# A change to a kernel

A Trainium2 kernel in raw Bass. Each change is traced through the code before it is run; then its result is given, and at the end why.

## The inputs

From the reference program:

~~~python
D_MODEL = 1024
BATCH = 1
SEQ = 1024
DEPTH = 1
GRID_W = 64
CTX_LEN = 256
N_MOD = 6
D_MIX = D_MODEL
D_REC = D_MIX // 2
REC_HEADS = 8
REC_HEAD_DIM = D_REC // REC_HEADS
CONV_W = 4
LRU_C = 8.0
D_POOL = D_MIX // 4
POOL_WINDOWS = (2, 4, 8, 16)
POOL_GROUP = D_POOL // len(POOL_WINDOWS)
D_FOUR = D_MIX - D_REC - D_POOL
FOUR_HEADS = 4
FOUR_HEAD_DIM = D_FOUR // FOUR_HEADS
D_IN = 2 * D_REC + D_POOL + D_FOUR
N_GROUPS = 4
EXPERTS_PER_GROUP = 4
N_EXPERTS = N_GROUPS * EXPERTS_PER_GROUP
TOP_K_EXPERT = 2
D_EXPERT = 512
EPS = 1e-6
kernel_name = 'hybrid_rglru_pool_fourier_hmoe_dit'
~~~

The reference program's inputs, by name, type and shape:

~~~text
x: float32 [1, 1024, 1024]
c: float32 [1, 1024]
ctx: float32 [1, 256, 1024]
c_ctx: float32 [1024]
mod_w: float32 [1, 1024, 6144]
mod_b: float32 [1, 6144]
norm_mix_g: float32 [1, 1024]
norm_ffn_g: float32 [1, 1024]
w_in: float32 [1, 1024, 1536]
conv_w: float32 [1, 4, 512]
conv_b: float32 [1, 512]
rec_gate_a_w: float32 [1, 2, 8, 64, 64]
rec_gate_a_b: float32 [1, 2, 512]
rec_gate_x_w: float32 [1, 2, 8, 64, 64]
rec_gate_x_b: float32 [1, 2, 512]
rec_lambda: float32 [1, 2, 512]
pool_w: float32 [1, 4, 64, 64]
pool_scale: float32 [1, 256]
fourier_w: float32 [1, 4, 64, 64]
w_out: float32 [1, 1024, 1024]
router_group_w: float32 [1, 1024, 4]
router_group_b: float32 [1, 4]
router_expert_w: float32 [1, 1024, 16]
router_expert_b: float32 [1, 16]
expert_w_gate: float32 [1, 16, 1024, 512]
expert_w_up: float32 [1, 16, 1024, 512]
expert_w_down: float32 [1, 16, 512, 1024]
final_norm_g: float32 [1024]
~~~

## The kernel

This version passes the check below. Parts that the changes do not touch are left out, as marked.

~~~python
from contextlib import ExitStack
import numpy as np
import concourse.bass as bass
from concourse import mybir
F32 = mybir.dt.float32
F32R = mybir.dt.float32r
BF16 = mybir.dt.bfloat16
I32 = mybir.dt.int32
ALU = mybir.AluOpType
ACT = mybir.ActivationFunctionType
AX = mybir.AxisListType
P = 128
D = 1024
KD = D // P
SEQ = 1024
NT = SEQ // P
CTX = 256
NC_ = CTX // P
ROWS, COLS = 16, 64
D_REC, D_POOL, D_FOUR = 512, 256, 256
D_IN = 2 * D_REC + D_POOL + D_FOUR
NI = D_REC // P
TOT = CTX + SEQ
HALF = 512
GRID_PAD = 8
NE, NG, EPG = 16, 4, 4
DE = 512
KE = DE // P
EPS = 1e-6
GELU_C = float(np.sqrt(2.0 / np.pi))
MAXT = SEQ * 2 // P + NE
TAB = MAXT + 2
NFLD = 5
CO = {}
# ... lines 35 to 40 left out
NCONST = _at
PV = {}
# ... lines 43 to 47 left out
NPV = _at
def constants():
    c = np.zeros((P, NCONST), np.float32)
    def put(name, value):
        c[:, CO[name][0]:CO[name][1]] = value
# ... lines 53 to 81 left out
def build(nc, x, c, ctx, c_ctx, mod_w, mod_b, norm_mix_g, norm_ffn_g, w_in, conv_w, conv_b, gate_a_w, gate_a_b,
          gate_x_w, gate_x_b, lam, pool_w, pool_scale, fourier_w, w_out, rg_w, rg_b, re_w, re_b, wg, wu, wd,
          final_g, consts, dft, out):
    xn_d = nc.dram_tensor("normed_rows", [SEQ, D], F32).ap()
    x1_d = nc.dram_tensor("mixed_rows", [SEQ, D], F32).ap()
    y_d = nc.dram_tensor("expert_rows", [MAXT, P, D], F32).ap()
    es = ExitStack()
    with es:
# ... lines 90 to 92 left out
        def at(name, shape, dt, off):
            size = int(np.prod(shape[1:])) * (2 if dt == BF16 else 4)
            assert base + off + size <= end, (name, base + off + size - end)
            free_at[0] = max(free_at[0], off + size)
            return nc.alloc_sbuf_tensor_at(name, list(shape), dt, offset=base + off)
        cursor = [0]
        def keep(name, shape, dt=F32):
            off = cursor[0]
            size = int(np.prod(shape[1:])) * (2 if dt == BF16 else 4)
            cursor[0] += (size + 31) // 32 * 32
            return at(name, shape, dt, off)
        def sem(name):
            return es.enter_context(nc.semaphore(name))
        bank = [es.enter_context(nc.psum_tensor(f"bank{i}", [P, HALF], F32)) for i in range(8)]
# ... lines 107 to 115 left out
        stat = keep("stat", [P, 64])
        LG = keep("LG", [P, NT, NG + NE])
# ... lines 118 to 121 left out
        PHASE = cursor[0]
        def K(name):
            return cst[:, CO[name][0]:CO[name][1]]
        ident, ones = K("ident"), K("ones")
        def V(name, i=None):
            a, b = PV[name]
            return pv[:, a:b] if i is None else pv[:, a + i:a + i + 1]
# ... lines 129 to 140 left out
        macc = at("macc", [P, D], F32, o); o += 4096
        rec0 = o
        RH = [at(f"RH{d}", [P, TOT], F32, o + 5120 * d) for d in range(2)]
        IH = [at(f"IH{d}", [P, TOT], F32, o + 10240 + 5120 * d) for d in range(2)]
        AA = [at(f"AA{d}", [P, TOT], F32, o + 20480 + 5120 * d) for d in range(2)]
        Q = at("Q", [P, TOT], F32, o + 30720); o += 35840
        U = [at(f"U{d}", [P, TOT], F32, o + 5120 * d) for d in range(2)]; o += 10240
        ZPL = TOT + 6
# ... lines 149 to 161 left out
        wfb = at("wfb", [P, 2, P], F32, o); o += 1024
        csw = at("csw", [P, 2, 256], F32, PHASE + 32768 + 6 * 4096)
        wpb = at("wpb", [P, 2, P], F32, o); o += 1024
        lamw = at("lamw", [P, 6, 2 * NI], F32, o); o += 192
        hb_ = at("hb_", [P, 4, NI], F32, o); o += 64
        NX = 3
# ... lines 168 to 170 left out
        h2 = at("h2", [P, KD, P], F32, rec0 + 28672)
        o = PHASE
        WP = at("WP", [P, KE, 2, 3 * D], F32R, o); o += KE * 2 * 3 * D * 4
        raw = at("raw", [P, KE, 3 * D], F32, o); o += KE * 3 * D * 4
# ... lines 175 to 180 left out
        RK = at("RK", [P, NE, NT], F32, o); o += 512
        rkt = at("rkt", [P, NT], F32, o); o += 32
        RV = at("RV", [P, NE, NT, NFLD], BF16, o); o += 1280
# ... lines 184 to 188 left out
        R_ = {}
# ... lines 190 to 194 left out
            v_ = rs[:, ra:ra + size]
            if n_ == "rem":
                v_ = v_.rearrange("p (e t) -> p e t", t=NT)
            elif len(sh_) == 1:
                v_ = v_.rearrange("p (t a) -> p t a", a=4)
            elif len(sh_) == 2:
                v_ = v_.rearrange("p (t a b) -> p t a b", a=4, b=4)
            R_[n_] = v_
            ra += size
        NF = 4
        fa = [at(f"fa{n}", [P, D], F32, PHASE + 4096 * n) for n in range(NF)]
        fb = [at(f"fb{n}", [P, D], F32, PHASE + 16384 + 4096 * n) for n in range(NF)]
        fj = [at(f"fj{n}", [P, D], F32, PHASE + 32768 + 4096 * n) for n in range(2)]
        fx = at("fx", [P, NT, D], F32, PHASE + 98304)
        gfin = at("gfin", [P, D], F32, PHASE + 98304 + 32768)
        s_cst = sem("consts_in")
        s_prow = sem("param_rows_in")
        s_x = sem("x_in")
        s_rw = sem("router_in")
        s_bd = sem("blockdiag_in")
        s_gb2 = sem("mix_gate_bias_in")
        s_gb5 = sem("ffn_gate_bias_in")
# ... lines 217 to 245 left out
        s_y = sem("recurrent_done")
        s_gp = sem("gelu_poly")
        s_gth = sem("gelu_tanh")
        s_gel = sem("gelu_ready")
# ... lines 250 to 259 left out
        s_macc = sem("mod_summed")
        s_m25 = sem("mod_product")
        s_mrow = sem("mod_ready")
        s_mix = sem("mix_ready")
        s_mixu = sem("mix_taken")
# ... lines 265 to 306 left out
        s_held = sem("pool_held")
        s_end = sem("experts_finished")
        s_zp = sem("conv_pads_zeroed")
        s_tri = sem("bf16_constants")
        s_tpa = sem("h_ready_scalar")
        s_tpv = sem("h_ready_vector")
        s_hgu = sem("gate_up_hi")
        s_hdn = sem("down_hi")
        s_pch = sem("prepare_chain")
        s_fg = [sem(f"expert_rows_in{n}") for n in range(NF)]
        s_gb3 = sem("shift_bias_in")
        s_gb4 = sem("scale_bias_in")
        s_gff = sem("ffn_gain_in")
        s_fl = [sem(f"sums_in{n}") for n in range(NF)]
        s_fx1 = sem("final_sum")
        s_fs = sem("final_square")
        s_fm = sem("final_mean")
        s_fr = sem("final_root")
        s_fo = sem("final_row")
        s_out = [sem(f"out_stored{n}") for n in range(NF)]
        COLT = [("x", 0), ("g", 0), ("p", 0), ("x", 1), ("g", 1), ("p", 1), ("x", 2), ("g", 2), ("x", 3), ("g", 3),
                ("f", 0), ("f", 1)]
        OFF = {"x": 0, "g": D_REC, "p": 2 * D_REC, "f": 2 * D_REC + D_POOL}
        GATES_AFTER = {("p", 0): 0, ("p", 1): 1, ("g", 2): 2, ("g", 3): 3}
        UNITS = [(ct, part) for ct in COLT for part in ((("c",) if ct[0] == "x" else ()) + (0, 1))]
        UNIT = {u: n for n, u in enumerate(UNITS)}
        GPARTS = [(CTX, HALF), (CTX + HALF, HALF), (0, CTX)]
        GUNITS = [(i, d, g, q) for i in range(NI) for d in range(2) for g in range(2) for q in range(3)]
        NMC = 6 * D // 256
        MORD = (0, 1, 2, 5, 3, 4)
        MCH = D // 256
        block = es.enter_context(nc.Block())
        @block.sync
        def _(sp):
# ... lines 341 to 353 left out
            def load_mod(n):
                if 2 <= n < 2 * MCH + 2:
                    sp.wait_ge(s_modu, n - 1)
                if n >= 2 * MCH + 2:
                    sp.wait_ge(s_modv, n - 1 - 2 * MCH)
                a = MORD[n // MCH] * D + n % MCH * 256
                sp.dma_start(mring[:, n % 2], mv[:, :, a:a + 256]).then_inc(s_mod[n % 2], 16)
# ... lines 361 to 368 left out
            def load_win(n):
                if n >= 3:
                    sp.wait_ge(s_z, UNIT[(COLT[n - 3], 1)] + 1)
                a = OFF[COLT[n][0]] + COLT[n][1] * P
                sp.dma_start(wring[:, n % 3], wv[:, :, a:a + P]).then_inc(s_win[n % 3], 16)
# ... lines 374 to 376 left out
            for d in range(2):
                for g, w in enumerate((gate_a_w, gate_x_w)):
                    for h in range(2):
                        sp.dma_start(bdg[64 * h:64 * h + 64, 2 * d + g, :, 64 * h:64 * h + 64],
# ... lines 381 to 434 left out
            def load_gate_up(e, j):
                for g, w in enumerate((wg, wu)):
                    a = w[0, e] if isinstance(e, int) else w[0, e].rearrange("a k n -> (a k) n")
                    sp.dma_start(raw[:, j, g * D:(g + 1) * D].rearrange("p (k n) -> p k n", n=HALF),
                                 a[2 * P * j:2 * P * (j + 1), :].rearrange("(k p) n -> p k n", p=P)).then_inc(s_rgu[j], 16)
            def load_down(e, j):
                a = wd[0, e] if isinstance(e, int) else wd[0, e].rearrange("a h n -> (a h) n")
                sp.dma_start(raw[:, j, 2 * D:], a[j * P:(j + 1) * P, :]).then_inc(s_rdn[j], 16)
# ... lines 443 to 445 left out
            for n in range(2):
                sp.wait_ge(s_xnd[n], 16 * (NT // 2))
            sp.wait_ge(s_mrow, 8)
            for j in range(KE):
                load_gate_up(0, j)
# ... lines 451 to 458 left out
                    load_down(bass.ds(e, 1), j)
            for j in range(KE):
                sp.wait_ge(s_logu[j], NE)
                sp.wait_ge(s_lod[j], NE)
            for h in range(2):
                sp.dma_start(fx[:, 4 * h:4 * h + 4], x1v[:, 4 * h:4 * h + 4]).then_inc(s_fl[h], 16)
            sp.dma_start(gfin[:], final_g.partition_broadcast(P)).then_inc(s_gf, 16)
            ov = out[0].rearrange("(t p) d -> p t d", p=P)
            for t in range(NT):
                n = t % NF
                sp.wait_ge(s_fo, t + 1)
                sp.dma_start(ov[:, t], fb[n][:]).then_inc(s_out[n], 16)
            for n in range(NF):
                sp.wait_ge(s_out[n], 16 * (NT // NF))
        @block.gpsimd
        def _(pool):
            pool.memset(g5[:], 0.0).then_inc(s_zero, 1)
            pool.memset(held[:], 0.0).then_inc(s_held, 1)
            pool.memset(zpad[:], 0.0).then_inc(s_zp, 1)
            pool.memset(bdg[:], 0.0).then_inc(s_bd0, 1)
            pool.memset(wfb[:], 0.0).then_inc(s_bd0, 1)
            pool.memset(wpb[:], 0.0).then_inc(s_bd0, 1)
            pool.wait_ge(s_cst, 16)
            pool.tensor_copy(tri_b[:], K("tri")).then_inc(s_tri, 1)
            pool.tensor_copy(ones_b[:], ones).then_inc(s_tri, 1)
            chain = [0]
            def link(ins):
                chain[0] += 1
                ins.then_inc(s_pc, 1)
                pool.wait_ge(s_pc, chain[0])
            def add(o_, a_, b_):
                return pool.tensor_tensor(o_, a_, b_, ALU.add)
# ... lines 491 to 523 left out
            def hold(n):
                pool.wait_ge(s_held, n + 1)
                pool.tensor_tensor(held[:], held[:], held[:], ALU.mult).then_inc(s_held, 1)
            def split_down(e1, j):
                pool.wait_ge(s_hdn, 4 * e1 + j + 1)
                pool.tensor_tensor(WP[:, j, 1, 2 * D:], raw[:, j, 2 * D:], WP[:, j, 0, 2 * D:].bitcast(F32),
                                   ALU.subtract).then_inc(s_lod[j], 1)
            def gather(q):
                pool.wait_ge(s_ids, q + 1)
                if not isinstance(q, int):
                    hold(q - 2)
                pool.indirect_dma_start(out=xg[:], out_offset=None, in_=xn_d,
                                        in_offset=bass.IndirectOffsetOnAxis(ap=idg[:, 0:1], axis=0)).then_inc(s_xg, 16)
            for n in range(2):
# ... lines 538 to 543 left out
            W = pool.value_load(tab[0:1, 3, 0:1], min_val=NE, max_val=MAXT)
            with pool.Fori(0, MAXT // 2) as it:
                with pool.If(2 * it < W):
                    for par in range(2):
                        s = 2 * it + par
                        L = pool.value_load(tab[0:1, 2, bass.ds(s, 1)], min_val=0, max_val=1)
# ... lines 550 to 554 left out
                                split_down(E1, j)
            Wl = pool.value_load(tab[0:1, 3, 1:2], min_val=NE, max_val=MAXT)
            for n in range(2):
                pool.wait_ge(s_ys[n], 8 * Wl + 16)
            pool.wait_ge(s_xg, 16 * Wl + 32)
            hold(Wl)
            pool.memset(stat[:, 63:64], 0.0).then_inc(s_end, 1)
            y_rows = y_d.rearrange("s p d -> (s p) d")
            for t in range(NT):
                n = t % NF
                if t >= NF:
                    pool.wait_ge(s_out[n], 16 * (t // NF))
                for a, buf in enumerate((fa, fb)):
                    pool.indirect_dma_start(out=buf[n][:], out_offset=None, in_=y_rows,
                                            in_offset=bass.IndirectOffsetOnAxis(ap=pos[:, a, t:t + 1], axis=0))\
                        .then_inc(s_fg[n], 16)
        @block.tensor
        def _(pe):
            pe.wait_ge(s_cst, 16)
            pe.wait_ge(s_prow, 16 * len(PV))
            pe.transpose(bank[7][:, 0:NPV], prow[0:NPV, :], ident[0:NPV, 0:NPV]).then_inc(s_pvp, 1)
            pe.wait_ge(s_silu, 1)
            for n in range(2 * MCH):
                pe.wait_ge(s_mod[n % 2], 16 * (n // 2 + 1))
                for h in range(2):
# ... lines 580 to 600 left out
            for m in range(2):
                for q, name in enumerate(("cos64", "sin64")):
                    mm = pe.matmul(bank[7][:, (2 * m + q) * P:(2 * m + q + 1) * P], K(name), wfb[:, m, :],
                                   start=True, stop=True)
            mm.then_inc(s_csw, 1)
            pe.wait_ge(s_tpa, 12)
            pe.wait_ge(s_tpv, 12)
            def z_tile(n):
                ct = COLT[n]
                pe.wait_ge(s_win[n % 3], 16 * (n // 3 + 1))
                for part in ((("c",) if ct[0] == "x" else ()) + (0, 1)):
                    u = UNIT[(ct, part)]
                    if u >= 4:
                        pe.wait_ge(s_zu, u - 3)
                    o_ = bank[u % 4][:, 0:CTX] if part == "c" else bank[u % 4][:]
                    for k in range(KD):
                        src = hTc[:, k, :] if part == "c" else hT[:, k, part * HALF:(part + 1) * HALF]
                        mm = pe.matmul(o_, wring[:, n % 3, k, :], src, start=k == 0, stop=k == KD - 1)
                    mm.then_inc(s_z, 1)
                    last = mm
                return last
            def gates(i):
                pe.wait_ge(s_conv, i + 1)
                for d in range(2):
                    for g in range(2):
                        for q, (a, w) in enumerate(GPARTS):
                            n = GUNITS.index((i, d, g, q))
                            if n >= 3:
                                pe.wait_ge(s_gu, n - 2)
                            pe.matmul(bank[4 + n % 3][:, 0:w], bdg[:, 2 * d + g, i, :], U[i % 2][:, a:a + w],
                                      start=True, stop=True).then_inc(s_g, 1)
            def mod_product(m):
                i = MORD.index(m) - 2
                pe.wait_ge(s_macc, i + 1)
                for h in range(2):
                    if i + h:
                        pe.wait_ge(s_mrow, 2 * i + h)
                    pe.matmul(bank[7][:], ones, macc[:, h * HALF:(h + 1) * HALF], start=True,
                              stop=True).then_inc(s_m25, 1)
            MOD_AFTER = {5: 2, 7: 5, 9: 3, 11: 4}
            pe.wait_ge(s_cswc, 1)
            for n, ct in enumerate(COLT):
                z_tile(n)
                if ct in GATES_AFTER:
                    gates(GATES_AFTER[ct])
                if n in MOD_AFTER:
                    mod_product(MOD_AFTER[n])
            NU = len(UNITS)
            pe.wait_ge(s_zu, NU)
            pe.wait_ge(s_pd, 2)
            for i in range(NT):
                u = NU + i
                pe.wait_ge(s_zu, u - 3)
                for m, zf in enumerate((zf0, zf1)):
                    mm = pe.matmul(bank[u % 4][:, m * 256:(m + 1) * 256], zf[:, i * P:(i + 1) * P], csw[:, m, :],
                                   start=True, stop=True)
                mm.then_inc(s_z, 1)
            pe.wait_ge(s_mrow, 8)
            pe.wait_ge(s_gu, len(GUNITS))
            for m in range(2):
                for h in range(2):
                    q = 2 * m + h
                    if q >= 2:
                        pe.wait_ge(s_py, q - 1)
                    pe.matmul(bank[6 + q % 2][:], wpb[:, m, :], yT[:, 4 + m, h * HALF:(h + 1) * HALF], start=True,
                              stop=True).then_inc(s_pm, 1)
            pe.wait_ge(s_zu, NU + NT)
            for k in range(NT):
# ... lines 669 to 679 left out
            def out_proj(t):
                for h in range(2):
                    u = 2 * t + h
                    if u >= 4:
                        pe.wait_ge(s_mixu, u - 3)
                    for k in range(KD):
                        mm = pe.matmul(bank[u % 4][:], yT[:, k, t * P:(t + 1) * P],
                                       wout_sb[:, k, h * HALF:(h + 1) * HALF], start=k == 0, stop=k == KD - 1)
                    mm.then_inc(s_mix, 1)
            def turn(t):
                pe.wait_ge(s_xn, t + 1)
                if t >= 1:
                    pe.wait_ge(s_h2, t)
                for k in range(KD):
                    mm = pe.transpose(bank[4 + k // 4][:, (k % 4) * P:(k % 4 + 1) * P], xs[t % 2][:, k * P:(k + 1) * P],
                                      ident)
                mm.then_inc(s_t2, 1)
            def logits(t):
                pe.wait_ge(s_h2, t + 1)
                if t >= 1:
                    pe.wait_ge(s_lg, t)
                for k in range(KD):
                    mm = pe.matmul(bank[6][:, 0:NG + NE], h2[:, k, :], rw[:, k, :], start=k == 0, stop=k == KD - 1)
                mm.then_inc(s_lgp, 1)
# ... lines 704 to 721 left out
            def slot_numbers(q, E1, first=False):
                pe.wait_ge(s_oh, q + 1)
                if not first or q:
                    pe.wait_ge(s_idf, q)
                for i in range(NT):
                    mm = pe.matmul(bank[2][:, 0:NFLD], oh[:, i, :],
                                   RV[:, E1, i, :] if isinstance(E1, int) else
                                   RV[:, bass.ds(E1, 1), i, :].rearrange("p a n -> p (a n)"),
                                   start=i == 0, stop=i == NT - 1)
                mm.then_inc(s_idx, 1)
            def turn_rows(q, r):
                if r == 0:
                    pe.wait_ge(s_xg, 16 * q + 16)
                for k in range(4):
                    kk = 4 * r + k
                    mm = pe.transpose(bank[(3, 6)[r]][:, k * P:(k + 1) * P], xg[:, kk * P:(kk + 1) * P], ident)
                mm.then_inc(s_xgt, 1)
# ... lines 739 to 752 left out
            def turn_hidden(s, h):
                pe.wait_ge(s_hid, 2 * s + h + 1)
                for j in range(2 * h, 2 * h + 2):
                    mm = pe.transpose(bank[(7, 0)[h]][:, j * P:(j + 1) * P], sg[:, j * P:(j + 1) * P], ident)
                mm.then_inc(s_hT, 1)
# ... lines 758 to 772 left out
            W = pe.value_load(tab[0:1, 3, 0:1], min_val=NE, max_val=MAXT)
# ... lines 774 to 776 left out
            with pe.Fori(0, MAXT // 2) as it:
                with pe.If(2 * it < W):
                    for par in range(2):
                        s = 2 * it + par
                        E = pe.value_load(tab[0:1, 0, bass.ds(s, 1)], min_val=0, max_val=NE - 1)
# ... lines 782 to 795 left out
        def _(act):
            A_ = act.activation
# ... lines 798 to 802 left out
            for t in range(NT + NC_):
                src = ctxt[:, t] if t < NC_ else xt[:, t - NC_]
                if t >= 2:
                    act.wait_ge(s_ss, t - 1)
                A_(AA[t % 2][:, 0:D], src, ACT.Square, accum_out=stat[:, t:t + 1]).then_inc(s_ss, 1)
            act.wait_ge(s_ms, 1)
            A_(stat[:, 0:10], stat[:, 0:10], ACT.Sqrt).then_inc(s_sq, 1)
            def h_unit(n):
                part = n // KD
                k = n % KD
                g = 1 if part == 0 else 0
                dst = hTc[:, k, :] if part == 0 else hT[:, k, (part - 1) * HALF:part * HALF]
                return k, g, dst, bank[n % 4][:, 0:CTX if part == 0 else HALF]
# ... lines 816 to 838 left out
            def take_g(i):
                if i >= 2:
                    act.wait_ge(s_y, i - 1)
                if i >= 1:
                    act.wait_ge(s_gel, i)
                for part in (0, 1):
                    u = UNIT[(("g", i), part)]
                    act.wait_ge(s_z, u + 1)
                    A_(gz[i % 2][:, part * HALF:(part + 1) * HALF], bank[u % 4][:], ACT.Copy)
                    A_(gt[:, part * HALF:(part + 1) * HALF], bank[u % 4][:], ACT.Square).then_inc(s_zu, 1)
            def gelu_tanh(i):
                act.wait_ge(s_gp, i + 1)
                A_(gt[:], gt[:], ACT.Tanh, scale=GELU_C).then_inc(s_gth, 1)
            def take_p(m):
                for part in (0, 1):
                    u = UNIT[(("p", m), part)]
                    act.wait_ge(s_z, u + 1)
                    A_(yT[:, 4 + m, part * HALF:(part + 1) * HALF], bank[u % 4][:], ACT.Copy).then_inc(s_zu, 1)
            def take_f(m):
                if m == 0:
                    act.wait_ge(s_m25, 8)
                else:
                    act.wait_ge(s_conv, NI)
                for part in (0, 1):
                    u = UNIT[(("f", m), part)]
                    act.wait_ge(s_z, u + 1)
                    A_((zf0, zf1)[m][:, part * HALF:(part + 1) * HALF], bank[u % 4][:], ACT.Copy).then_inc(s_zu, 1)
# ... lines 866 to 882 left out
            def rec_root(i):
                for d in range(2):
                    act.wait_ge(s_rm, 2 * i + d + 1)
                    A_(RH[d][:], RH[d][:], ACT.Sqrt, scale=0.25).then_inc(s_rr, 1)
# ... lines 887 to 910 left out
            NU = len(UNITS)
# ... lines 912 to 922 left out
            for t in range(NT):
                act.wait_ge(s_x1, t + 1)
                A_(xm[t % 2][:], xr[t % NX][:], ACT.Square, accum_out=stat[:, 10 + t:11 + t]).then_inc(s_ss2, 1)
                act.wait_ge(s_ms2, t + 1)
                A_(stat[:, 18 + t:19 + t], stat[:, 10 + t:11 + t], ACT.Sqrt).then_inc(s_rt2, 1)
                act.wait_ge(s_t2, t + 1)
                if t >= 1:
# ... lines 930 to 937 left out
            def hi_gate_up(e1, j):
                act.wait_ge(s_rgu[j], 32 * e1 + 32)
                A_(WP[:, j, 0, 0:2 * D], raw[:, j, 0:2 * D], ACT.Copy).then_inc(s_hgu, 1)
            def hi_down(e1, j):
                act.wait_ge(s_rdn[j], 16 * e1 + 16)
                A_(WP[:, j, 0, 2 * D:], raw[:, j, 2 * D:], ACT.Copy).then_inc(s_hdn, 1)
            def hi_rows(q, p2, r):
                act.wait_ge(s_xgt, 2 * q + r + 1)
                A_(xp[:, p2, 0, 4 * r:4 * r + 4, :], bank[(3, 6)[r]][:].rearrange("p (k n) -> p k n", n=P),
                   ACT.Copy).then_inc(s_xgh, 1)
# ... lines 948 to 956 left out
            W = act.value_load(tab[0:1, 3, 0:1], min_val=NE, max_val=MAXT)
            with act.Fori(0, MAXT // 2) as it:
                with act.If(2 * it < W):
                    for par in range(2):
                        s = 2 * it + par
                        L = act.value_load(tab[0:1, 2, bass.ds(s, 1)], min_val=0, max_val=1)
# ... lines 963 to 985 left out
            for t in range(NT):
                act.wait_ge(s_fx1, t + 1)
                if t >= 2:
                    act.wait_ge(s_fs, t - 1)
                A_(fj[t % 2][:], fx[:, t], ACT.Square, accum_out=stat[:, 28 + t:29 + t]).then_inc(s_fs, 1)
                act.wait_ge(s_fm, t + 1)
                A_(stat[:, 36 + t:37 + t], stat[:, 28 + t:29 + t], ACT.Sqrt).then_inc(s_fr, 1)
        @block.vector
        def _(dve):
            chain = [0]
            def link(ins):
                chain[0] += 1
                ins.then_inc(s_dv, 1)
                dve.wait_ge(s_dv, chain[0])
# ... lines 1000 to 1004 left out
            link(tt(lamw[:, 0], lamw[:, 2], lamv, ALU.max))
            ts(lamw[:, 2], lamw[:, 2], 0.0, None, ALU.max).then_inc(s_lam, 1)
            for d in range(2):
                ts(hb_[:, 2 * d], V("ba")[:, d * NI:(d + 1) * NI], 0.5, None, ALU.mult)
                ts(hb_[:, 2 * d + 1], V("bx")[:, d * NI:(d + 1) * NI], 0.5, None, ALU.mult)
            link(dve.memset(stat[:], 0.0))
            dve.memset(stat[:, 62:63], 0.0).then_inc(s_pv, 1)
            dve.wait_ge(s_sil, 1)
            sc_ = silu_c[:].rearrange("p a k -> p (a k)")
            link(stt(out=sc_, in0=sc_, scalar=1.0, in1=pv[:, 0:2 * KD], op0=ALU.add, op1=ALU.mult))
            ts(sc_, sc_, 0.5, None, ALU.mult).then_inc(s_silu, 1)
            dve.wait_ge(s_lame, 1)
            e_, s2_, p_, s_ = lamw[:, 1], lamw[:, 3], lamw[:, 4], lamw[:, 5]
# ... lines 1018 to 1027 left out
            ts(s_, p_, -4.0, None, ALU.mult)
            ts(p_, p_, 4.0, None, ALU.mult).then_inc(s_lamc, 1)
            dve.wait_ge(s_ss, NT + NC_)
            ts(stat[:, 0:10], stat[:, 0:10], 1.0 / D, EPS, ALU.mult, ALU.add).then_inc(s_ms, 1)
            dve.wait_ge(s_sq, 1)
            link(dve.reciprocal(stat[:, 0:10], stat[:, 0:10]))
            for t in range(NT + NC_):
                src = ctxt[:, t] if t < NC_ else xt[:, t - NC_]
                ts(src, src, stat[:, t:t + 1], None, ALU.mult).then_inc(s_xs, 1)
            dve.wait_ge(s_modu, 2 * MCH)
            m01 = bank[6][:, 0:4 * KD].rearrange("p (j g) -> p j g", g=2)
# ... lines 1039 to 1044 left out
            for n in range(1, 3 * KD, 2):
# ... lines 1046 to 1049 left out
                ts(dst, bank[n % 4][:, 0:CTX if part == 0 else HALF], sc_mix[:, k, g:g + 1], sh_mix[:, k, g:g + 1],
                   ALU.mult, ALU.add).then_inc(s_tpv, 1)
            def conv(i):
                dve.wait_ge(s_zu, UNIT[(("x", i), 1)] + 1)
                for a, b, w in ((0, 0, CTX), (CTX, CTX + 3, SEQ)):
                    u = U[i % 2][:, a:a + w]
                    for tap in (0, 1, 3):
                        ins = stt(out=u, in0=zpad[:, b + tap:b + tap + w], scalar=V("convw", tap * NI + i), in1=u,
                                  op0=ALU.mult, op1=ALU.add)
                        if tap != 3:
                            link(ins)
                ins.then_inc(s_conv, 1)
            def gelu_poly(i):
                dve.wait_ge(s_zu, UNIT[(("g", i), 1)] + 1)
                link(ts(gt[:], gt[:], 0.044715, 1.0, ALU.mult, ALU.add))
                tt(gt[:], gt[:], gz[i % 2][:], ALU.mult).then_inc(s_gp, 1)
            def gelu_end(i):
                dve.wait_ge(s_gth, i + 1)
                stt(out=gz[i % 2][:], in0=gt[:], scalar=1.0, in1=gz[i % 2][:], op0=ALU.add,
                    op1=ALU.mult).then_inc(s_gel, 1)
            def rec_input(i):
                for d in range(2):
                    dve.wait_ge(s_ra, 2 * i + d + 1)
                    stt(out=IH[d][:], in0=IH[d][:], scalar=1.0, in1=U[i % 2][:], op0=ALU.add, op1=ALU.mult)
                    if d:
                        dve.wait_ge(s_rm, 2 * i + 1)
                    link(tt(Q[:], AA[d][:], AA[d][:], ALU.mult))
                    stt(out=RH[d][:], in0=Q[:], scalar=1.0, in1=RH[d][:], op0=ALU.add, op1=ALU.mult).then_inc(s_rm, 1)
            def rec_scan(i):
                for d in range(2):
                    dve.wait_ge(s_rr, 2 * i + d + 1)
                    link(tt(IH[d][:], IH[d][:], RH[d][:], ALU.mult))
                    if d == 0:
                        link(dve.tensor_tensor_scan(RH[0][:], AA[0][:], IH[0][:], 0.0, ALU.mult, ALU.add))
                    else:
                        r = lambda b_, lo, hi: b_[:, lo:hi][:, ::-1]
                        link(dve.tensor_tensor_scan(r(RH[1], 0, CTX), r(AA[1], 0, CTX), r(IH[1], 0, CTX), 0.0,
                                                    ALU.mult, ALU.add))
                        link(dve.tensor_tensor_scan(r(RH[1], CTX, TOT), r(AA[1], CTX, TOT), r(IH[1], CTX, TOT),
                                                    RH[1][:, 0:1], ALU.mult, ALU.add))
                link(tt(RH[0][:, CTX:], RH[0][:, CTX:], RH[1][:, CTX:], ALU.add))
                stt(out=yT[:, i, :], in0=gz[i % 2][:], scalar=0.5, in1=RH[0][:, CTX:], op0=ALU.mult,
                    op1=ALU.mult).then_inc(s_y, 1)
            def mod_sums(m):
                for q in range(MCH):
                    n = MORD.index(m) * MCH + q
                    dve.wait_ge(s_mod[n % 2], 16 * (n // 2 + 1))
                    dst = macc[:, q * 256:(q + 1) * 256]
                    for k in range(KD):
                        ck = silu_c[:, 0, k:k + 1]
                        if k == 0:
                            link(ts(dst, mring[:, n % 2, k, :], ck, None, ALU.mult))
                        else:
                            ins = stt(out=dst, in0=mring[:, n % 2, k, :], scalar=ck, in1=dst, op0=ALU.mult,
                                      op1=ALU.add)
                            if k < KD - 1:
                                link(ins)
                    ins.then_inc(s_modv, 1)
                    dve.wait_ge(s_modv, n + 1 - 2 * MCH)
                dve.memset(stat[:, 62:63], 0.0).then_inc(s_macc, 1)
            def mod_end(m):
                i = MORD.index(m) - 2
                g = {2: g2, 5: g5, 3: shr, 4: scr}[m]
                dve.wait_ge({2: s_gb2, 5: s_gb5, 3: s_gb3, 4: s_gb4}[m], 16)
                for h in range(2):
                    dve.wait_ge(s_m25, 2 * i + h + 1)
                    tt(g[:, h * HALF:(h + 1) * HALF], g[:, h * HALF:(h + 1) * HALF], bank[7][:],
                       ALU.add).then_inc(s_mrow, 1)
                if m == 4:
                    dve.wait_ge(s_mrow, 8)
                    dve.wait_ge(s_gff, 16)
                    link(stt(out=scr[:], in0=scr[:], scalar=1.0, in1=gff[:], op0=ALU.add, op1=ALU.mult))
            conv(0)
            gelu_poly(0)
            mod_sums(2)
            gelu_end(0)
            rec_input(0)
            conv(1)
            rec_scan(0)
            gelu_poly(1)
            mod_end(2)
            mod_sums(5)
            gelu_end(1)
            rec_input(1)
            conv(2)
            rec_scan(1)
            gelu_poly(2)
            mod_end(5)
            mod_sums(3)
            gelu_end(2)
            rec_input(2)
            conv(3)
            rec_scan(2)
            gelu_poly(3)
            mod_end(3)
            mod_sums(4)
            gelu_end(3)
            rec_input(3)
            rec_scan(3)
            mod_end(4)
            for m in range(2):
                dve.wait_ge(s_fc, m + 1)
                cs = (gt, Q)[m]
                tt(yT[:, 6 + m, 0:HALF], cs[:, 0:HALF], bank[2 + m][:], ALU.add)
                tt(yT[:, 6 + m, HALF + 1:SEQ][:, ::-1], cs[:, 1:HALF], bank[2 + m][:, 1:HALF], ALU.subtract)
                dve.tensor_copy(yT[:, 6 + m, HALF:HALF + 1], bank[4 + m][:, 0:1]).then_inc(s_fy, 1)
            for t in range(NT + 1):
                if t < NT:
                    xb, tmp = xr[t % NX], xm[t % 2]
# ... lines 1159 to 1165 left out
                    dve.wait_ge(s_ss2, t + 1)
                    ts(stat[:, 10 + t:11 + t], stat[:, 10 + t:11 + t], 1.0 / D, EPS, ALU.mult,
                       ALU.add).then_inc(s_ms2, 1)
                    dve.wait_ge(s_rt2, t + 1)
                    link(dve.reciprocal(stat[:, 18 + t:19 + t], stat[:, 18 + t:19 + t]))
                    if t >= 2:
                        dve.wait_ge(s_xnd[t % 2], 16 * (t // 2))
                        dve.wait_ge(s_t2, t - 1)
                    link(stt(out=xs[t % 2][:], in0=xb[:], scalar=stat[:, 18 + t:19 + t], in1=scr[:], op0=ALU.mult,
                             op1=ALU.mult))
                    tt(xs[t % 2][:], xs[t % 2][:], shr[:], ALU.add).then_inc(s_xn, 1)
# ... lines 1177 to 1184 left out
            def b4(a):
                return a.unsqueeze(2).to_broadcast([P, NT, 4])
            def first_max(src, mx, hot, key, km):
                link(dve.tensor_reduce(mx, src, AX.X, ALU.max))
                link(tt(key, src, b4(mx), ALU.is_equal))
                link(tt(key, key, f4, ALU.mult))
                link(dve.tensor_reduce(km, key, AX.X, ALU.max))
                link(tt(hot, key, b4(km), ALU.is_equal))
# ... lines 1193 to 1196 left out
            first_max(R_["les"], R_["m1"], R_["oh1"], R_["key"], R_["km"])
            link(stt(out=R_["les"], in0=R_["oh1"], scalar=-3e38, in1=R_["les"], op0=ALU.mult, op1=ALU.add))
            first_max(R_["les"], R_["m2"], R_["oh2"], R_["key"], R_["km"])
            tt(R_["ex"], R_["m2"], R_["m1"], ALU.subtract).then_inc(s_e1, 1)
            dve.wait_ge(s_e2, 1)
            link(dve.tensor_reduce(R_["pg"], R_["d"], AX.X, ALU.add))
            dve.wait_ge(s_e2, 2)
            link(ts(R_["w1"], R_["ex"], 1.0, None, ALU.add))
            link(tt(R_["w1"], R_["w1"], R_["pg"], ALU.mult))
            link(ts(R_["w1"], R_["w1"], 2.0, None, ALU.mult))
# ... lines 1207 to 1243 left out
            link(dve.tensor_tensor_scan(inc, K("ones")[:, 0:NE], nt_, 0.0, ALU.mult, ALU.add))
# ... lines 1245 to 1278 left out
            def lo_gate_up(e1, j):
                dve.wait_ge(s_hgu, 4 * e1 + j + 1)
                tt(WP[:, j, 1, 0:2 * D], raw[:, j, 0:2 * D], WP[:, j, 0, 0:2 * D].bitcast(F32),
                   ALU.subtract).then_inc(s_logu[j], 1)
            NLINK = 2
            def plink(q, ins, k):
                ins.then_inc(s_pch, 1)
                dve.wait_ge(s_pch, NLINK * q + k)
            def prepare_slots(q, E1, T1):
                rk1 = RK[:, E1, :] if isinstance(E1, int) else RK[:, bass.ds(E1, 1), :].rearrange("p a n -> p (a n)")
                s0 = K("slot0")[:, 0:1] if isinstance(T1, int) else K("slot0")[:, bass.ds(T1, 1)]
                plink(q, ts(rkt[:], rk1, s0, None, ALU.subtract), 1)
                if not isinstance(q, int) or q:
                    dve.wait_ge(s_idx, q)
                tt(oh[:], K("iota").unsqueeze(1).to_broadcast([P, NT, P]),
                   rkt[:].unsqueeze(2).to_broadcast([P, NT, P]), ALU.is_equal).then_inc(s_oh, 1)
            def slot_ids(q):
                dve.wait_ge(s_idx, q + 1)
                if not isinstance(q, int) or q:
                    dve.wait_ge(s_pch, NLINK * q)
                dve.tensor_copy(idf[:, 0:NFLD], bank[2][:, 0:NFLD]).then_inc(s_idf, 1)
                dve.wait_ge(s_idf, q + 1)
                if not isinstance(q, int) or q:
                    dve.wait_ge(s_xg, 16 * q)
                tt(idg[:], idf[:, 0:1], idf[:, 1:2], ALU.add).then_inc(s_ids, 1)
            def slot_gates(q, p2):
                dve.tensor_reduce(gcol[:, p2], idf[:, 2:5], AX.X, ALU.add).then_inc(s_pch, 1)
            def lo_rows(q, p2, r):
                dve.wait_ge(s_xgh, 2 * q + r + 1)
                tt(xp[:, p2, 1, 4 * r:4 * r + 4, :], bank[(3, 6)[r]][:].rearrange("p (k n) -> p k n", n=P),
                   xp[:, p2, 0, 4 * r:4 * r + 4, :].bitcast(F32), ALU.subtract).then_inc(s_xgr, 1)
# ... lines 1310 to 1322 left out
            W = dve.value_load(tab[0:1, 3, 0:1], min_val=NE, max_val=MAXT)
            with dve.Fori(0, MAXT // 2) as it:
                with dve.If(2 * it < W):
                    for par in range(2):
                        s = 2 * it + par
                        L = dve.value_load(tab[0:1, 2, bass.ds(s, 1)], min_val=0, max_val=1)
# ... lines 1329 to 1336 left out
                        dve.wait_ge(s_sg, s + 1)
                        stt(out=sg[:], in0=sg[:], scalar=1.0, in1=bank[0][:], op0=ALU.add,
                            op1=ALU.mult).then_inc(s_sil2, 1)
                        dve.wait_ge(s_sil2, s + 1)
# ... lines 1341 to 1357 left out
                        for h in range(2):
                            hs = slice(h * HALF, (h + 1) * HALF)
                            stt(out=ysc[:, par, hs], in0=bank[4 + h][:], scalar=gcol[:, par, 0:1], in1=g5[:, hs],
                                op0=ALU.mult, op1=ALU.mult).then_inc(s_ye, 1)
                        dve.wait_ge(s_ye, 2 * s + 4)
                        slot_gates(s + 2, par)
            for h in range(2):
                dve.wait_ge(s_fl[h], 16)
            dve.wait_ge(s_gf, 16)
            def final_sum(t):
                n = t % NF
                dve.wait_ge(s_fg[n], 32 * (t // NF + 1))
                link(tt(fa[n][:], fa[n][:], fb[n][:], ALU.add))
                tt(fx[:, t], fx[:, t], fa[n][:], ALU.add).then_inc(s_fx1, 1)
            def final_row(t):
                dve.wait_ge(s_fs, t + 1)
                ts(stat[:, 28 + t:29 + t], stat[:, 28 + t:29 + t], 1.0 / D, EPS, ALU.mult, ALU.add).then_inc(s_fm, 1)
                dve.wait_ge(s_fr, t + 1)
                link(dve.reciprocal(stat[:, 36 + t:37 + t], stat[:, 36 + t:37 + t]))
                stt(out=fb[t % NF][:], in0=fx[:, t], scalar=stat[:, 36 + t:37 + t], in1=gfin[:], op0=ALU.mult,
                    op1=ALU.mult).then_inc(s_fo, 1)
            for t in range(NT):
                final_sum(t)
                if t >= 1:
                    final_row(t - 1)
            final_row(NT - 1)
_INS = ["x", "c", "ctx", "c_ctx", "mod_w", "mod_b", "norm_mix_g", "norm_ffn_g", "w_in", "conv_w", "conv_b",
        "rec_gate_a_w", "rec_gate_a_b", "rec_gate_x_w", "rec_gate_x_b", "rec_lambda", "pool_w", "pool_scale",
        "fourier_w", "w_out", "router_group_w", "router_group_b", "router_expert_w", "router_expert_b",
        "expert_w_gate", "expert_w_up", "expert_w_down", "final_norm_g"]
def kernel(**inputs):
# ... lines 1389 to 1393 left out
    for name in _INS + ["consts", "dft"]:
        a = {"consts": packed, "dft": dft}[name] if name in ("consts", "dft") else np.ascontiguousarray(inputs[name])
        arrays[f"in_{name}"] = a
        args.append(nc.dram_tensor(f"in_{name}", a.shape, mybir.dt.from_np(a.dtype), kind="ExternalInput").ap())
    args.append(nc.dram_tensor("result", (1, SEQ, D), F32, kind="ExternalOutput").ap())
# ... lines 1399 to 1402 left out
~~~

## The check

Each version is built for the chip and then run in the instruction-level simulator with its race detector on. The run must end, and the outputs must be finite and agree with the reference within bounds. A version can fail by a data race, a semaphore race, a deadlock, NaN or inf, wrong values, a read of memory that it has not written, or a refusal by the build. The simulator fills memory that was never written with NaN and refuses most reads of bytes that still belong to an earlier tile.

## Change 1, to the kernel above

~~~diff
--- before.py
+++ after.py
@@ -201,10 +201,9 @@
                 v_ = v_.rearrange("p (t a b) -> p t a b", a=4, b=4)
             R_[n_] = v_
             ra += size
-        NF = 4
-        fa = [at(f"fa{n}", [P, D], F32, PHASE + 4096 * n) for n in range(NF)]
-        fb = [at(f"fb{n}", [P, D], F32, PHASE + 16384 + 4096 * n) for n in range(NF)]
-        fj = [at(f"fj{n}", [P, D], F32, PHASE + 32768 + 4096 * n) for n in range(2)]
+        fa = [at(f"fa{n}", [P, D], F32, PHASE + 4096 * n) for n in range(NT)]
+        fb = [at(f"fb{n}", [P, D], F32, PHASE + 32768 + 4096 * n) for n in range(NT)]
+        fj = [at(f"fj{n}", [P, D], F32, PHASE + 65536 + 4096 * n) for n in range(2)]
         fx = at("fx", [P, NT, D], F32, PHASE + 98304)
         gfin = at("gfin", [P, D], F32, PHASE + 98304 + 32768)
         s_cst = sem("consts_in")
@@ -313,17 +312,17 @@
         s_hgu = sem("gate_up_hi")
         s_hdn = sem("down_hi")
         s_pch = sem("prepare_chain")
-        s_fg = [sem(f"expert_rows_in{n}") for n in range(NF)]
+        s_fg = [sem(f"expert_rows_in{n}") for n in range(NT)]
         s_gb3 = sem("shift_bias_in")
         s_gb4 = sem("scale_bias_in")
         s_gff = sem("ffn_gain_in")
-        s_fl = [sem(f"sums_in{n}") for n in range(NF)]
+        s_fl = [sem(f"x1_back{n}") for n in range(2)]
         s_fx1 = sem("final_sum")
         s_fs = sem("final_square")
         s_fm = sem("final_mean")
         s_fr = sem("final_root")
         s_fo = sem("final_row")
-        s_out = [sem(f"out_stored{n}") for n in range(NF)]
+        s_out = sem("out_stored")
         COLT = [("x", 0), ("g", 0), ("p", 0), ("x", 1), ("g", 1), ("p", 1), ("x", 2), ("g", 2), ("x", 3), ("g", 3),
                 ("f", 0), ("f", 1)]
         OFF = {"x": 0, "g": D_REC, "p": 2 * D_REC, "f": 2 * D_REC + D_POOL}
@@ -465,11 +464,9 @@
             sp.dma_start(gfin[:], final_g.partition_broadcast(P)).then_inc(s_gf, 16)
             ov = out[0].rearrange("(t p) d -> p t d", p=P)
             for t in range(NT):
-                n = t % NF
                 sp.wait_ge(s_fo, t + 1)
-                sp.dma_start(ov[:, t], fb[n][:]).then_inc(s_out[n], 16)
-            for n in range(NF):
-                sp.wait_ge(s_out[n], 16 * (NT // NF))
+                sp.dma_start(ov[:, t], fb[t][:]).then_inc(s_out, 16)
+            sp.wait_ge(s_out, 16 * NT)
         @block.gpsimd
         def _(pool):
             pool.memset(g5[:], 0.0).then_inc(s_zero, 1)
@@ -561,13 +558,10 @@
             pool.memset(stat[:, 63:64], 0.0).then_inc(s_end, 1)
             y_rows = y_d.rearrange("s p d -> (s p) d")
             for t in range(NT):
-                n = t % NF
-                if t >= NF:
-                    pool.wait_ge(s_out[n], 16 * (t // NF))
                 for a, buf in enumerate((fa, fb)):
-                    pool.indirect_dma_start(out=buf[n][:], out_offset=None, in_=y_rows,
+                    pool.indirect_dma_start(out=buf[t][:], out_offset=None, in_=y_rows,
                                             in_offset=bass.IndirectOffsetOnAxis(ap=pos[:, a, t:t + 1], axis=0))\
-                        .then_inc(s_fg[n], 16)
+                        .then_inc(s_fg[t], 16)
         @block.tensor
         def _(pe):
             pe.wait_ge(s_cst, 16)
@@ -629,22 +623,22 @@
                                 pe.wait_ge(s_gu, n - 2)
                             pe.matmul(bank[4 + n % 3][:, 0:w], bdg[:, 2 * d + g, i, :], U[i % 2][:, a:a + w],
                                       start=True, stop=True).then_inc(s_g, 1)
-            def mod_product(m):
+            def mod_product(m, h):
                 i = MORD.index(m) - 2
                 pe.wait_ge(s_macc, i + 1)
-                for h in range(2):
-                    if i + h:
-                        pe.wait_ge(s_mrow, 2 * i + h)
-                    pe.matmul(bank[7][:], ones, macc[:, h * HALF:(h + 1) * HALF], start=True,
-                              stop=True).then_inc(s_m25, 1)
-            MOD_AFTER = {5: 2, 7: 5, 9: 3, 11: 4}
+                if i + h:
+                    pe.wait_ge(s_mrow, 2 * i + h)
+                pe.matmul(bank[7][:], ones, macc[:, h * HALF:(h + 1) * HALF], start=True,
+                          stop=True).then_inc(s_m25, 1)
+            MOD_AFTER = {3: [(2, 0)], 4: [(2, 1)], 6: [(5, 0)], 7: [(5, 1)], 8: [(3, 0)], 9: [(3, 1)],
+                         11: [(4, 0), (4, 1)]}
             pe.wait_ge(s_cswc, 1)
             for n, ct in enumerate(COLT):
                 z_tile(n)
+                for m, h in MOD_AFTER.get(n, []):
+                    mod_product(m, h)
                 if ct in GATES_AFTER:
                     gates(GATES_AFTER[ct])
-                if n in MOD_AFTER:
-                    mod_product(MOD_AFTER[n])
             NU = len(UNITS)
             pe.wait_ge(s_zu, NU)
             pe.wait_ge(s_pd, 2)
@@ -1107,15 +1101,13 @@
                     ins.then_inc(s_modv, 1)
                     dve.wait_ge(s_modv, n + 1 - 2 * MCH)
                 dve.memset(stat[:, 62:63], 0.0).then_inc(s_macc, 1)
-            def mod_end(m):
+            def mod_end(m, h):
                 i = MORD.index(m) - 2
                 g = {2: g2, 5: g5, 3: shr, 4: scr}[m]
                 dve.wait_ge({2: s_gb2, 5: s_gb5, 3: s_gb3, 4: s_gb4}[m], 16)
-                for h in range(2):
-                    dve.wait_ge(s_m25, 2 * i + h + 1)
-                    tt(g[:, h * HALF:(h + 1) * HALF], g[:, h * HALF:(h + 1) * HALF], bank[7][:],
-                       ALU.add).then_inc(s_mrow, 1)
-                if m == 4:
+                dve.wait_ge(s_m25, 2 * i + h + 1)
+                tt(g[:, h * HALF:(h + 1) * HALF], g[:, h * HALF:(h + 1) * HALF], bank[7][:], ALU.add).then_inc(s_mrow, 1)
+                if (m, h) == (4, 1):
                     dve.wait_ge(s_mrow, 8)
                     dve.wait_ge(s_gff, 16)
                     link(stt(out=scr[:], in0=scr[:], scalar=1.0, in1=gff[:], op0=ALU.add, op1=ALU.mult))
@@ -1124,29 +1116,18 @@
             mod_sums(2)
             gelu_end(0)
             rec_input(0)
-            conv(1)
-            rec_scan(0)
-            gelu_poly(1)
-            mod_end(2)
-            mod_sums(5)
-            gelu_end(1)
-            rec_input(1)
-            conv(2)
-            rec_scan(1)
-            gelu_poly(2)
-            mod_end(5)
-            mod_sums(3)
-            gelu_end(2)
-            rec_input(2)
-            conv(3)
-            rec_scan(2)
-            gelu_poly(3)
-            mod_end(3)
-            mod_sums(4)
-            gelu_end(3)
-            rec_input(3)
+            for i, (m, m_next) in enumerate(((2, 5), (5, 3), (3, 4))):
+                conv(i + 1)
+                mod_end(m, 0)
+                rec_scan(i)
+                gelu_poly(i + 1)
+                mod_end(m, 1)
+                mod_sums(m_next)
+                gelu_end(i + 1)
+                rec_input(i + 1)
             rec_scan(3)
-            mod_end(4)
+            mod_end(4, 0)
+            mod_end(4, 1)
             for m in range(2):
                 dve.wait_ge(s_fc, m + 1)
                 cs = (gt, Q)[m]
@@ -1365,16 +1346,15 @@
                 dve.wait_ge(s_fl[h], 16)
             dve.wait_ge(s_gf, 16)
             def final_sum(t):
-                n = t % NF
-                dve.wait_ge(s_fg[n], 32 * (t // NF + 1))
-                link(tt(fa[n][:], fa[n][:], fb[n][:], ALU.add))
-                tt(fx[:, t], fx[:, t], fa[n][:], ALU.add).then_inc(s_fx1, 1)
+                dve.wait_ge(s_fg[t], 32)
+                link(tt(fa[t][:], fa[t][:], fb[t][:], ALU.add))
+                tt(fx[:, t], fx[:, t], fa[t][:], ALU.add).then_inc(s_fx1, 1)
             def final_row(t):
                 dve.wait_ge(s_fs, t + 1)
                 ts(stat[:, 28 + t:29 + t], stat[:, 28 + t:29 + t], 1.0 / D, EPS, ALU.mult, ALU.add).then_inc(s_fm, 1)
                 dve.wait_ge(s_fr, t + 1)
                 link(dve.reciprocal(stat[:, 36 + t:37 + t], stat[:, 36 + t:37 + t]))
-                stt(out=fb[t % NF][:], in0=fx[:, t], scalar=stat[:, 36 + t:37 + t], in1=gfin[:], op0=ALU.mult,
+                stt(out=fb[t][:], in0=fx[:, t], scalar=stat[:, 36 + t:37 + t], in1=gfin[:], op0=ALU.mult,
                     op1=ALU.mult).then_inc(s_fo, 1)
             for t in range(NT):
                 final_sum(t)
~~~

### Trace

1. The diff, hunk by hunk.
   - Buffers: `NF = 4` goes. `fa` and `fb` become 8 tiles each, at PHASE+0 and PHASE+32768. `fj` moves to PHASE+65536.
   - Semaphores: `s_fg` has 8, `s_fl` has 2, `s_out` is one.
   - sync tail: the store reads `fb[t]`, and one wait of 16*NT follows.
   - gpsimd tail: the wait on `s_out` goes; the gathers fill `fa[t]` and `fb[t]` and raise `s_fg[t]`.
   - tensor: `mod_product(m, h)` issues one half; `MOD_AFTER` moves earlier and runs before `gates`. Bank 7, `macc`, `s_macc`, `s_mrow` and `s_m25` are touched.
   - vector: `mod_end(m, h)` adds one half; the schedule becomes a loop.
   - vector tail: `final_sum` and `final_row` index by t.

2. Addresses. `fa` covers 0..32768, `fb` 32768..65536 and `fj` 65536..73728. `fx` begins at 98304 and `gfin` at 131072, so the five do not overlap. The top of the area does not grow, so no space sum is needed.

3. What lay in 0..73728? `WP` is 4*2*3072*4 = 98304 bytes, 24576 per j. The old tail tiles ended at 40960, in j=1; the new ones reach the end of j=2. Could an engine still touch `WP[:, 2]`?
   - Writers are ACT (hi), DVE (`lo_gate_up`) and Pool (`split_down`). Readers are the matmuls and the lo computations.
   - The first new write is Pool's gather, after `pool.wait_ge(s_ys[n], 8 * Wl + 16)` for both n. A stored y row follows a DVE `s_ye` instruction that read banks 4 and 5, and that follows the down product over all four j. The Trainium skill states that matmuls complete in program order, so earlier reads of every j are finished.
   - The sync queue waits `s_logu[j]` and `s_lod[j]` for NE, which indicates 16 splits per j.
   - The bodies of gate_up and down are left out; the printed chain covers j=2 just as it covers j=0 and 1.

4. `fj` write: ACT writes `fj[0]` after `s_fx1 >= 1`, which follows `s_fg[0] >= 32`, which follows Pool's waits. `fj[t % 2]` is reused at t=2 after `s_fs >= 1`. Closed.

5. Final tiles by hand. t=0: two gathers take `s_fg[0]` to 32; DVE waits 32, adds into `fa[0]` under `link`, and adds into `fx`. `final_row(0)` writes `fb[0]`, whose read was linked. The store waits `s_fo >= 1`. t=4: `fa[4]`, `fb[4]` and `s_fg[4]` are fresh, so Pool needs no wait for a store. t=7: the same with slot 7. No gather targets a tile that is already stored from, so the removed wait protected nothing that remains.

6. Does the shared `s_out` mix increments? Eight stores raise it to 128 and the only wait is for 128, the full total. The skill's warning about partial counts concerns intermediate values, and none is awaited. For `s_fg[t]`, 32 is also the full total of two. Semaphores go from 4+4+4 to 8+2+1, one fewer. `s_fl` is used with h in 0..1 only. No printed line still names `NF`.

7. Sixteen gathers may now be in flight. Each is 128 rows of 4096 bytes, about 8 rows per DMA engine, so about 128 descriptors per engine plus completions. At 16 bytes that is near 2 KiB per ring, small against the 16 KiB carveout.

8. Unit numbers for the PE schedule: x0 0-2, g0 3-4, p0 5-6, x1 7-9, g1 10-11, p1 12-13, x2 14-16, g2 17-18, x3 19-21, g3 22-23, f0 24-25, f1 26-27.

9. First trip. After z_tile(3), `mod_product(2,0)` waits `s_macc >= 1`. DVE gets there through conv(0), gelu_poly(0) and mod_sums(2), which need units up to 4 and the mod ring. Next z_tile(4) needs `s_zu` up to 8. `mod_product(2,1)` waits `s_mrow >= 1`, from `mod_end(2,0)` after gelu_end(0), rec_input(0) and conv(1). gates(0) were issued before z_tile(3) and conv(1) needs unit 9, already issued. No printed cycle.

10. Does DVE wait for PE in turn? rec_scan(0) waits ACT's root, and gelu_poly(1) needs unit 11, issued before `mod_product(2,1)`. `mod_end(2,1)` waits `s_m25 >= 2`. mod_sums(5) then overwrites `macc` after both products have read it.

11. Middle trip. `mod_product(5,0)` after z_tile(6) waits `s_macc >= 2` and `s_mrow >= 2`. mod_sums(5) needs rec_scan(0), gelu_poly(1) and `mod_end(2,1)`, all served by earlier PE work. `mod_product(5,1)` after z_tile(7) waits `s_mrow >= 3`, set after gelu_end(1), rec_input(1) and conv(2); gates(1) and x2 (unit 16) precede it. gates(2) follow and wait `s_conv >= 3`, which DVE has passed by then. The pair for m=3 repeats this: (3,0) after x3, (3,1) after g3 waits 5, conv(3) needs unit 21, issued.

12. Last trip. (4,0) waits `s_macc >= 4` and `s_mrow >= 6`; (4,1) waits 7, from `mod_end(4,0)` after rec_scan(3). Both stay after z_tile(11) and gates(3). ACT's `take_f(0)` waits `s_m25 >= 8`; z_tile(11) needs `s_zu` at most 24, that is units 0..23, so the PE reaches (4,0) without f0 being taken. ACT's call order is left out, but neither this last PE order nor DVE's order there has moved.

13. Bank 7 and counts. Every product but the first waits for `s_mrow` 1..7, so each overwrite follows the DVE read. Each half's `s_m25` number is 2i+h+1, in issue order on both engines. gates use banks 4..6 and z_tile 0..3, so moving the products ahead of gates shares no bank. `g` halves are disjoint, and `scr` is combined only after `s_mrow >= 8`.

14. DVE neighbours. `mod_end(2,0)` between conv(1) and rec_scan(0) touches only `g2` and bank 7. gelu_poly(1) moved relative to neither `gt` nor `gz` use. `link` counts in emission order, so the loop keeps the chain values right.

15. Can the sync queue starve the earlier products? `load_win(7)` waits `s_z` of tile 4, which now sits behind `mod_product(2,0)`, which needs `load_mod(11)`. If `load_mod(11)` were issued after `load_win(7)`, the queue would lock. `load_mod(15)` against `load_win(10)` has the same form, and so have the bias loads `s_gb2`, `s_gb5` and `s_gb3`, now awaited before rec_scan. The order of these issues is among the left-out lines and is not guessed at. This stays open.

16. Weighing. No printed line gives a race, a wrong count or an overlap. The riskiest new access is the gather into `fb` and the `fj` write over `WP[:, 2]`, closed by `pool.wait_ge(s_ys[n], 8 * Wl + 16)`. The remaining danger is a hang from the unseen load order in step 15. The forecast is a pass.

Verdict before the run: it passes the check (chance of passing: 80 in 100).

### Result

The version passed the check.

## Why change 1 passed

A near version deadlocked:

~~~text
DeadlockException: Deadlock detected!
simulate(): machine quiescent with 19 timeline(s) still parked — deadlock:
  core 0 I-1116: parked on SemWait { wait: SyncWait { sync_type: semaphore, id: 157, ant_name: Some("mod_ready"), wait_mode: sem_ge_imm, wait_value: Some(1), wait_reg: None }, receive_overhead_ns: 29 }
  core 0 I-241: parked on SemWait { wait: SyncWait { sync_type: semaphore, id: 112, ant_name: Some("modw_used_by_dve"), wait_mode: sem_ge_imm, wait_value: Some(5), wait_reg: None }, receive_overhead_ns: 0 }
[cut]
~~~

From that version to this one:

~~~diff
--- before.py
+++ after.py
@@ -624,18 +624,18 @@
                             pe.matmul(bank[4 + n % 3][:, 0:w], bdg[:, 2 * d + g, i, :], U[i % 2][:, a:a + w],
                                       start=True, stop=True).then_inc(s_g, 1)
-            def mod_product(m):
+            def mod_product(m, h):
                 i = MORD.index(m) - 2
                 pe.wait_ge(s_macc, i + 1)
-                for h in range(2):
-                    if i + h:
-                        pe.wait_ge(s_mrow, 2 * i + h)
-                    pe.matmul(bank[7][:], ones, macc[:, h * HALF:(h + 1) * HALF], start=True,
-                              stop=True).then_inc(s_m25, 1)
-            MOD_AFTER = {3: 2, 6: 5, 9: 3, 11: 4}
+                if i + h:
+                    pe.wait_ge(s_mrow, 2 * i + h)
+                pe.matmul(bank[7][:], ones, macc[:, h * HALF:(h + 1) * HALF], start=True,
+                          stop=True).then_inc(s_m25, 1)
+            MOD_AFTER = {3: [(2, 0)], 4: [(2, 1)], 6: [(5, 0)], 7: [(5, 1)], 8: [(3, 0)], 9: [(3, 1)],
+                         11: [(4, 0), (4, 1)]}
             pe.wait_ge(s_cswc, 1)
             for n, ct in enumerate(COLT):
                 z_tile(n)
-                if n in MOD_AFTER:
-                    mod_product(MOD_AFTER[n])
+                for m, h in MOD_AFTER.get(n, []):
+                    mod_product(m, h)
                 if ct in GATES_AFTER:
                     gates(GATES_AFTER[ct])
@@ -1102,13 +1102,11 @@
                     dve.wait_ge(s_modv, n + 1 - 2 * MCH)
                 dve.memset(stat[:, 62:63], 0.0).then_inc(s_macc, 1)
-            def mod_end(m):
+            def mod_end(m, h):
                 i = MORD.index(m) - 2
                 g = {2: g2, 5: g5, 3: shr, 4: scr}[m]
                 dve.wait_ge({2: s_gb2, 5: s_gb5, 3: s_gb3, 4: s_gb4}[m], 16)
-                for h in range(2):
-                    dve.wait_ge(s_m25, 2 * i + h + 1)
-                    tt(g[:, h * HALF:(h + 1) * HALF], g[:, h * HALF:(h + 1) * HALF], bank[7][:],
-                       ALU.add).then_inc(s_mrow, 1)
-                if m == 4:
+                dve.wait_ge(s_m25, 2 * i + h + 1)
+                tt(g[:, h * HALF:(h + 1) * HALF], g[:, h * HALF:(h + 1) * HALF], bank[7][:], ALU.add).then_inc(s_mrow, 1)
+                if (m, h) == (4, 1):
                     dve.wait_ge(s_mrow, 8)
                     dve.wait_ge(s_gff, 16)
@@ -1119,27 +1117,16 @@
             gelu_end(0)
             rec_input(0)
-            conv(1)
-            rec_scan(0)
-            gelu_poly(1)
-            mod_end(2)
-            mod_sums(5)
-            gelu_end(1)
-            rec_input(1)
-            conv(2)
-            rec_scan(1)
-            gelu_poly(2)
-            mod_end(5)
-            mod_sums(3)
-            gelu_end(2)
-            rec_input(2)
-            conv(3)
-            rec_scan(2)
-            gelu_poly(3)
-            mod_end(3)
-            mod_sums(4)
-            gelu_end(3)
-            rec_input(3)
+            for i, (m, m_next) in enumerate(((2, 5), (5, 3), (3, 4))):
+                conv(i + 1)
+                mod_end(m, 0)
+                rec_scan(i)
+                gelu_poly(i + 1)
+                mod_end(m, 1)
+                mod_sums(m_next)
+                gelu_end(i + 1)
+                rec_input(i + 1)
             rec_scan(3)
-            mod_end(4)
+            mod_end(4, 0)
+            mod_end(4, 1)
             for m in range(2):
                 dve.wait_ge(s_fc, m + 1)
~~~

The place most easily broken is the PE wait between the two halves of a modulation product. The second half runs `pe.wait_ge(s_mrow, 2 * i + h)`, here value 1, and only DVE's first `mod_end` half supplies it.

The near version used `MOD_AFTER = {3: 2, 6: 5, 9: 3, 11: 4}` with both halves together. After z_tile(3) the PE issued half 0 and then waited for `s_mrow` 1. DVE's `mod_end(2)` stood after `gelu_poly(1)`, which waits for `s_zu` of unit 11. That unit belongs to z_tile(4), queued on the PE behind the same wait. The message fits: I-1116 is parked on "mod_ready" at 1, very likely the PE. I-241, parked on "modw_used_by_dve" at 5, is likely `load_mod(14)`, which waits for `mod_sums(5)`, and DVE runs that after `mod_end(2)`.

Here `mod_end(m, 0)` directly follows `conv(i + 1)`, before `rec_scan(i)` and `gelu_poly(i + 1)`. conv(1) needs unit 9, already issued. The PE's (2,1) comes after z_tile(4), so unit 11 is ahead of it. The starting kernel was safe because product 2 came after tile 5. The deciding rule comes from the code: each engine's stream is in order, so a wait must not stand ahead of the work that satisfies it.

The trace in hindsight. The forecast was right. Steps 9 and 10 decided it: conv(1) needs unit 9, and gelu_poly(1) needs unit 11, "issued before `mod_product(2,1)`". Steps 11 and 12 carry this through `s_mrow` 2 to 7. The recounted units, bytes and semaphore values agree. Step 15 rested on the left-out order of loads and stayed open; the pass shows that this order does not hang in the simulated run. Step 3 leaned partly on the left-out bodies of gate_up and down, and step 7's descriptor estimate was a guess; the pass fits step 3, while ring capacity on a chip is not run.

To carry over. When a cross-engine handshake is moved earlier in an in-order stream, list for each half what the other engine must finish before it answers, and check that all of it is already issued ahead of the wait.
